# A change to a kernel

A Trainium2 kernel in Tile. Each change is traced through the code before it is run; then its result is given, and at the end why.

## The inputs

From the reference program:

~~~python
D_MODEL = 2048
BATCH = 1
SEQ = 512
DEPTH = 1
DEC_BATCH = 1
DEC_SEQ = 64
PAST_LEN = 512
CHUNK = 64
N_HEADS = 8
HEAD_DIM = 128
ATTN_W = N_HEADS * HEAD_DIM
CONV_GROUPS = 8
CONV_CH = D_MODEL - ATTN_W
CONV_WIDTH = 3
IN_COLS = 3 * ATTN_W + 3 * CONV_CH
D_FF = ((8 * D_MODEL + 3 * 256 - 1) // (3 * 256)) * 256
QBLOCK = 128
EPS = 1e-6
kernel_name = "stick_breaking_shortconv_hybrid_stream_step"
_drawn_inputs = setup_inputs
def setup_inputs(seed: int = 0) -> dict:
    key = jax.random.key(seed)
    ks = jax.random.split(key, 20)
    f32 = jnp.float32
    nrm = lambda k, shape, s: jax.random.normal(k, shape, f32) * s
    return {
        "x_prompt": nrm(ks[0], (BATCH, SEQ, D_MODEL), 1.0),
        "x_sample": nrm(ks[1], (DEC_BATCH, DEC_SEQ, D_MODEL), 1.0),
        "cache_k": nrm(ks[2], (DEPTH, DEC_BATCH, PAST_LEN, N_HEADS, HEAD_DIM), 1.0),
        "cache_v": nrm(ks[3], (DEPTH, DEC_BATCH, PAST_LEN, N_HEADS, HEAD_DIM), 1.0),
        "state_conv": nrm(ks[4], (DEPTH, DEC_BATCH, CONV_WIDTH - 1, CONV_CH), 1.0),
        "g_norm1": 1.0 + nrm(ks[5], (DEPTH, D_MODEL), 0.01),
        "w_in": nrm(ks[6], (DEPTH, D_MODEL, IN_COLS), D_MODEL ** -0.5),
        "g_q": 1.0 + nrm(ks[7], (DEPTH, HEAD_DIM), 0.01),
        "g_k": 1.0 + nrm(ks[8], (DEPTH, HEAD_DIM), 0.01),
        "conv_w": nrm(ks[9], (DEPTH, CONV_WIDTH, CONV_CH), CONV_WIDTH ** -0.5),
        "g_attn_out": 1.0 + nrm(ks[10], (DEPTH, ATTN_W), 0.01),
        "g_conv_out": 1.0 + nrm(ks[11], (DEPTH, CONV_CH), 0.01),
        "w_out": nrm(ks[12], (DEPTH, D_MODEL, D_MODEL), D_MODEL ** -0.5),
        "g_norm2": 1.0 + nrm(ks[13], (DEPTH, D_MODEL), 0.01),
        "w_gate": nrm(ks[14], (DEPTH, D_MODEL, D_FF), D_MODEL ** -0.5),
        "w_up": nrm(ks[15], (DEPTH, D_MODEL, D_FF), D_MODEL ** -0.5),
        "w_down": nrm(ks[16], (DEPTH, D_FF, D_MODEL), D_FF ** -0.5),
    }
def setup_inputs(seed=0):
    import zlib
    import numpy as np
    out = dict(_drawn_inputs(seed))
    spreads = {}
    factors = {'g_norm1': 3.739,
     'g_q': 8.0,
     'g_k': 5.404,
     'g_attn_out': 47.129,
     'g_conv_out': 43.536,
     'g_norm2': 31.593,
     'state_conv': 3.977}
    for name, (base, spread) in spreads.items():
        noise = np.random.default_rng([zlib.crc32(name.encode()), seed]).standard_normal(out[name].shape)
        drawn = base * np.exp(spread * noise) if base else spread * noise
        out[name] = __import__('jax').numpy.asarray(drawn.astype(out[name].dtype))
    for name, factor in factors.items():
        out[name] = (out[name] * factor).astype(out[name].dtype)
    return out
~~~

## The kernel

This version passes the check below.

~~~python
import heapq
import math
from contextlib import ExitStack
import concourse.bass as bass
import concourse.tile as tile
from concourse import mybir
from concourse.masks import make_identity
from concourse._compat import with_exitstack
F32 = mybir.dt.float32
F32R = mybir.dt.float32r
AF = mybir.ActivationFunctionType
ALU = mybir.AluOpType
PSUM = bass.MemoryType.PSUM
P = 128
TP = 512
TS = 64
T = TP + TS
HALF = T // 2
HALVES = ((0, HALF), (HALF, T))
D = 2048
KD = D // P
NH = 8
AW = NH * P
NG = 8
CW = NG * P
FF = 5632
NFF = FF // P
CH = 4
EPS = 1e-6
NEG = -1.0e30
QB = TP // P
class Pipeline:
    def __init__(self):
        self.now, self.seq, self.heap = 0, 0, []
    def spawn(self, gen, delay=0):
        self.seq += 1
        heapq.heappush(self.heap, (self.now + delay, self.seq, gen))
    def run_due(self):
        while self.heap and self.heap[0][0] <= self.now:
            gen = heapq.heappop(self.heap)[2]
            try:
                self.spawn(gen, next(gen))
            except StopIteration:
                pass
    def tick(self):
        self.now += 1
        self.run_due()
    def flush(self):
        while self.heap:
            self.now = max(self.now, self.heap[0][0])
            self.run_due()
@with_exitstack
def tile_hybrid_stream_step(
    ctx: ExitStack,
    tc: tile.TileContext,
    x_prompt, x_sample, cache_k, cache_v, state_conv, g_norm1, w_in, g_q, g_k, conv_w,
    g_attn_out, g_conv_out, w_out, g_norm2, w_gate, w_up, w_down,
    y_prompt, y_sample, k_prompt, v_prompt, conv_prompt, k_sample, v_sample, conv_sample,
):
    nc = tc.nc
    mm = nc.tensor.matmul
    xp, xs = x_prompt[0], x_sample[0]
    ck, cv = cache_k[0, 0], cache_v[0, 0]
    w_in, w_out, w_gate, w_up, w_down = w_in[0], w_out[0], w_gate[0], w_up[0], w_down[0]
    yp, ys = y_prompt[0], y_sample[0]
    kp, vp, ks, vs = k_prompt[0, 0], v_prompt[0, 0], k_sample[0, 0], v_sample[0, 0]
    ctx.enter_context(tc.manual_schedule(engines={mybir.EngineType.PE}))
    nc.scalar.preload_act_table_set("natural_log_exp_and_others")
    const = ctx.enter_context(tc.tile_pool(name="const", bufs=1, side="left"))
    wpool = ctx.enter_context(tc.tile_pool(name="wpool", bufs=2, side="left"))
    rpool = ctx.enter_context(tc.tile_pool(name="rpool", bufs=1, side="left"))
    tmp = ctx.enter_context(tc.tile_pool(name="tmp", bufs=2, side="left"))
    xt_dram = tc.dram_tile([KD, P, T], F32, name="xt_dram")
    ps_pj = ctx.enter_context(tc.tile_pool(name="ps_pj", bufs=3, space=PSUM))
    specs = []
    def col_chunk(w, col):
        specs.append((w[:, col : col + P].rearrange("(k p) c -> p k c", p=P), KD, P))
    for h in range(NH):
        for j in range(3):
            col_chunk(w_in, j * AW + h * P)
    for g in range(NG):
        for j in (1, 2, 0):
            col_chunk(w_in, 3 * AW + j * CW + g * P)
    for half in range(2):
        for c in range(D // 256):
            specs.append((w_out[half * AW : (half + 1) * AW, c * 256 : (c + 1) * 256]
                          .rearrange("(k p) c -> p k c", p=P), NH, 256))
    def down_specs(c):
        for d in range(D // 512):
            specs.append((w_down[c * CH * P : (c + 1) * CH * P, d * 512 : (d + 1) * 512]
                          .rearrange("(k p) c -> p k c", p=P), CH, 512))
    NCHK = NFF // CH
    ff_order = []
    for c in range(NCHK):
        for j in range(CH):
            ff_order.append(("gu", c * CH + j))
            if j == 0 and c > 0:
                ff_order.append(("down", c - 1))
    ff_order.append(("down", NCHK - 1))
    for kind, i in ff_order:
        if kind == "gu":
            col_chunk(w_gate, i * P)
            col_chunk(w_up, i * P)
        else:
            down_specs(i)
    ready = []
    def weight_tiles(i):
        src, nk, ncol = specs[i]
        raw = wpool.tile([P, 2048], F32, tag="raw", name=f"raw{i}")
        hi = wpool.tile([P, 2048], F32R, tag="whi", name=f"whi{i}")
        lo = wpool.tile([P, 2048], F32R, tag="wlo", name=f"wlo{i}")
        ready.append((hi.rearrange("p (k c) -> p k c", k=nk), lo.rearrange("p (k c) -> p k c", k=nk)))
        return raw, hi, lo, raw.rearrange("p (k c) -> p k c", k=nk), src
    def weight_parts(raw, hi, lo, a, b, lo_eng):
        nc.scalar.copy(out=hi[:, a:b], in_=raw[:, a:b])
        lo_eng.tensor_tensor(out=lo[:, a:b], in0=raw[:, a:b], in1=hi[:, a:b].bitcast(F32), op=ALU.subtract)
    def emit_weight(i):
        raw, hi, lo, raw3, src = weight_tiles(i)
        nc.sync.dma_start(out=raw3, in_=src)
        for a in (0, 1024):
            weight_parts(raw, hi, lo, a, a + 1024, nc.vector)
    pos = [0]
    def next_weight():
        i = pos[0]
        pos[0] += 1
        while len(ready) < min(i + 2, len(specs)):
            emit_weight(len(ready))
        out = ready[i]
        ready[i] = None
        return out
    pipe = Pipeline()
    def step(ps, whi, wlo, csl, xhi, xlo, k, nk, a, b):
        for n, (w_, x_) in enumerate(((whi, xhi), (wlo, xhi), (whi, xlo))):
            mm(ps, w_[:, k, csl], x_[:, k, a:b], start=(k == 0 and n == 0), stop=(k == nk - 1 and n == 2))
    def product(ps, whi, wlo, csl, xhi, xlo, nk, a, b):
        for k in range(nk):
            step(ps, whi, wlo, csl, xhi, xlo, k, nk, a, b)
            pipe.tick()
    def split(hi, lo, src, lo_eng=None):
        nc.scalar.copy(out=hi, in_=src)
        (lo_eng or nc.vector).tensor_tensor(out=lo, in0=src, in1=hi.bitcast(F32), op=ALU.subtract)
    ident = const.tile([P, P], F32, name="ident")
    make_identity(nc, ident)
    onef = const.tile([P, P], F32, name="onef")
    nc.vector.memset(onef, 1.0)
    oner = const.tile([P, P], F32R, name="oner")
    nc.vector.tensor_copy(oner, onef)
    neg1r = const.tile([P, P], F32R, name="neg1r")
    nc.vector.tensor_scalar(out=neg1r, in0=onef, scalar1=-1.0, scalar2=None, op0=ALU.mult)
    neg1f = const.tile([P, P], F32, name="neg1f")
    nc.vector.memset(neg1f, -1.0)
    trif = const.tile([P, P], F32, name="trif")
    nc.gpsimd.affine_select(out=trif, in_=neg1f, compare_op=ALU.is_ge, fill=0.0, base=0,
                            pattern=[[-1, P]], channel_multiplier=1)
    trir = const.tile([P, P], F32R, name="trir")
    nc.vector.tensor_copy(trir, trif)
    m01 = const.tile([P, P], F32, name="m01")
    nc.gpsimd.affine_select(out=m01, in_=onef, compare_op=ALU.is_ge, fill=0.0, base=-1,
                            pattern=[[1, P]], channel_multiplier=-1)
    mneg = const.tile([P, P], F32, name="mneg")
    nc.vector.tensor_scalar(out=mneg, in0=m01, scalar1=-NEG, scalar2=NEG, op0=ALU.mult, op1=ALU.add)
    s01 = const.tile([P, TS], F32, name="s01")
    nc.gpsimd.affine_select(out=s01, in_=onef[:, :TS], compare_op=ALU.is_ge, fill=0.0, base=TS - 1,
                            pattern=[[1, TS]], channel_multiplier=-1)
    nc.gpsimd.memset(s01[:TS, :], 0.0)
    sneg = const.tile([P, TS], F32, name="sneg")
    nc.vector.tensor_scalar(out=sneg, in0=s01, scalar1=-NEG, scalar2=NEG, op0=ALU.mult, op1=ALU.add)
    ps_z = tc.alloc_tile_pool(name="ps_z", bufs=1, space=PSUM)
    def misc(name):
        return ps_z.tile([P, 512], F32, tag="misc", name=name, bufs=2)
    rows = {}
    def load_vectors():
        r0 = 0
        for name, ap, n in (("gq", g_q[0], 1), ("gk", g_k[0], 1),
                            ("ga", g_attn_out[0], NH), ("gc", g_conv_out[0], NG),
                            ("cw", conv_w[0].rearrange("w d -> (w d)"), 3 * NG),
                            ("st", state_conv[0, 0].rearrange("w d -> (w d)"), 2 * NG), ("g2", g_norm2[0], KD)):
            rows[name] = r0
            nc.sync.dma_start(out=vraw[r0 : r0 + n, :], in_=ap.rearrange("(r c) -> r c", c=P))
            r0 += n
    g1c = const.tile([P, KD], F32, name="g1c")
    vec = const.tile([P, P], F32, name="vec")
    gqs = const.tile([P, 1], F32, name="gqs")
    def turn_vectors():
        ps = misc("ps_vec")
        nc.tensor.transpose(ps[:, :P], vraw, ident)
        nc.vector.tensor_copy(vec, ps[:, :P])
        nc.vector.tensor_scalar(out=gqs, in0=vec[:, rows["gq"] : rows["gq"] + 1], scalar1=1.0 / math.sqrt(P),
                                scalar2=None, op0=ALU.mult)
    epst = const.tile([P, 5], F32, name="epst")
    nc.vector.memset(epst, EPS)
    nhalf = const.tile([P, 5], F32, name="nhalf")
    nc.vector.memset(nhalf, -0.5)
    def col(name, i=0):
        return vec[:, rows[name] + i : rows[name] + i + 1]
    xpool = tc.alloc_tile_pool(name="xpool", bufs=1, side="right")
    xhi = xpool.tile([P, KD, T], F32R, name="xhi")
    xlo = xpool.tile([P, KD, T], F32R, name="xlo")
    apool = tc.alloc_tile_pool(name="apool", bufs=1, side="left")
    o_attn = apool.tile([P, NH, T], F32, name="o_attn")
    hpool = tc.alloc_tile_pool(name="hpool", bufs=1, side="left")
    vraw = hpool.tile([P, P], F32, name="vraw")
    nc.vector.memset(vraw, 0.0)
    g1raw = hpool.tile([KD, P], F32, name="g1raw")
    R1 = rpool.tile([P, T], F32, tag="R", name="R1", bufs=2)
    XCH = ((0, 1), (1, 2), (2, 4), (4, 6), (6, 8), (8, 12), (12, 16))
    SCH = ((0, 4), (4, 8), (8, 16))
    ssx = rpool.tile([P, 5, len(XCH)], F32, name="ssx")
    nc.vector.memset(ssx, 1.0)
    nc.vector.memset(ssx[:, 4, :], 0.0)
    nc.vector.memset(ssx[TS:, 4, :], 1.0)
    xin, xsn = {}, {}
    def load_x(c):
        k0, k1 = XCH[c]
        xin[c] = hpool.tile([P, 4, (k1 - k0) * P], F32, name=f"xin{c}")
        nc.sync.dma_start(out=xin[c], in_=xp[:, k0 * P : k1 * P].rearrange("(i p) c -> p i c", p=P))
    def load_s(c):
        k0, k1 = SCH[c]
        xsn[c] = hpool.tile([TS, (k1 - k0) * P], F32, name=f"xsn{c}")
        nc.sync.dma_start(out=xsn[c], in_=xs[:, k0 * P : k1 * P])
    def turn_samples(c):
        k0, k1 = SCH[c]
        pss = misc(f"psx_s{c}")
        for k in range(k1 - k0):
            nc.tensor.transpose(pss[:, k * TS : (k + 1) * TS], xsn[c][:, k * P : (k + 1) * P], ident[:TS, :TS])
        return pss
    def turn_x(kt, c, k, sc, pss):
        psx = ps_z.tile([P, 512], F32, tag=f"z{kt % 3}", name=f"psx{kt}")
        for i in range(4):
            nc.tensor.transpose(psx[:, i * P : (i + 1) * P], xin[c][:, i, k * P : (k + 1) * P], ident)
        if kt < NH:
            st = o_attn[:, kt, :]
        elif kt < KD - 1:
            st = hpool.tile([P, T], F32, tag="st", name=f"st{kt}", bufs=7)
        else:
            st = rpool.tile([P, T], F32, tag="R", name=f"st{kt}", bufs=2)
        nc.scalar.copy(out=st[:, :TP], in_=psx)
        ks_ = kt - SCH[sc][0]
        nc.scalar.copy(out=st[:, TP:], in_=pss[:, ks_ * TS : (ks_ + 1) * TS])
        stores.append((kt, st))
        nc.vector.tensor_scalar(out=xhi[:, kt, :], in0=st, scalar1=g1c[:, kt : kt + 1], scalar2=None, op0=ALU.mult)
        nc.vector.scalar_tensor_tensor(out=xlo[:, kt, :], in0=st, scalar=g1c[:, kt : kt + 1],
                                       in1=xhi[:, kt, :].bitcast(F32), op0=ALU.mult, op1=ALU.subtract)
    squares = [(c, i) for c in range(len(XCH)) for i in range(4)] + [(c, 4) for c in range(len(SCH))]
    def square(c, i):
        src = xin[c][:, i, :] if i < 4 else xsn[c]
        r = src.shape[0]
        nc.scalar.activation(out=src, in_=src, func=AF.Square, accum_out=ssx[:r, i, c : c + 1])
    LAG = 3
    stores = []
    with tc.manual_schedule(engines={mybir.EngineType.Activation, mybir.EngineType.DVE, mybir.EngineType.SP}):
        raw, hi, lo, raw3, src = weight_tiles(0)
        w0h, w0l = ready[0]
        def load_w0(q):
            nc.sync.dma_start(out=raw3[:, 4 * q : 4 * q + 4, :], in_=src[:, 4 * q : 4 * q + 4, :])
        load_x(0)
        load_s(0)
        nc.sync.dma_start(out=g1raw, in_=g_norm1[0].rearrange("(r c) -> r c", c=P))
        load_x(1)
        load_w0(0)
        load_x(2)
        load_x(3)
        load_s(1)
        load_w0(1)
        load_x(4)
        load_s(2)
        load_x(5)
        load_w0(2)
        load_x(6)
        load_w0(3)
        w1 = weight_tiles(1)
        nc.sync.dma_start(out=w1[3], in_=w1[4])
        q0ps = [ps_pj.tile([P, HALF], F32, tag="pj", name="pj") for _ in HALVES]
        for kt in range(KD + LAG):
            if kt == 14:
                load_vectors()
            if kt == KD - 1:
                for kt_, st in stores:
                    nc.sync.dma_start(out=xt_dram[kt_], in_=st)
                stores.clear()
            for sc, (k0, k1) in enumerate(SCH):
                if kt == k0:
                    pss, psc = turn_samples(sc), sc
            if kt == 0:
                psg = misc("ps_g1")
                nc.tensor.transpose(psg[:, :KD], g1raw, ident[:KD, :KD])
                nc.vector.tensor_copy(out=g1c, in_=psg[:, :KD])
            for c, (k0, k1) in enumerate(XCH):
                if k0 <= kt < k1:
                    turn_x(kt, c, kt - k0, psc, pss)
            if kt in (0, 4, 8, 12):
                weight_parts(raw, hi, lo, kt * P, (kt + 4) * P, nc.gpsimd)
            if kt in (15, 16):
                weight_parts(*w1[:3], (kt - 15) * 1024, (kt - 14) * 1024, nc.gpsimd)
            if kt >= 4 and squares and XCH[squares[0][0]][1] <= kt:
                square(*squares.pop(0))
            if kt >= LAG:
                for ps, (a, b) in zip(q0ps, HALVES):
                    step(ps, w0h, w0l, slice(0, P), xhi, xlo, kt - LAG, KD, a, b)
        pos[0] = 1
        while squares:
            square(*squares.pop(0))
        nc.sync.dma_start(out=xt_dram[KD - 1], in_=stores[0][1])
        turn_vectors()
        ssr = rpool.tile([P, 5], F32, name="ssr")
        nc.vector.reduce_sum(out=ssr, in_=ssx, axis=mybir.AxisListType.X)
        nc.vector.tensor_scalar(out=ssr, in0=ssr, scalar1=1.0 / D, scalar2=EPS, op0=ALU.mult, op1=ALU.add)
        rst = rpool.tile([P, 5], F32, name="rst")
        nc.gpsimd.tensor_tensor(out=rst, in0=ssr, in1=nhalf, op=ALU.pow)
    def row_scale():
        psr = misc("ps_r1")
        psr2 = misc("ps_r1s")
        for i in range(5):
            n = P if i < 4 else TS
            dst = psr[:, i * P : (i + 1) * P] if i < 4 else psr2[:, :TS]
            mm(dst, onef[:n, :], dg[:n, i, :n], start=True, stop=True)
        nc.vector.tensor_copy(R1[:, :TP], psr)
        nc.vector.tensor_copy(R1[:, TP:], psr2[:, :TS])
    hpool.release()
    def rsqrt_mean(dst, src, n, width):
        ms = tmp.tile([P, HALF], F32, tag="ms", name="ms", bufs=1)[:, :width]
        y = tmp.tile([P, HALF], F32, tag="y", name="y")[:, :width]
        t = tmp.tile([P, HALF], F32, tag="t", name="t", bufs=1)[:, :width]
        nc.vector.tensor_scalar(out=ms, in0=src, scalar1=1.0 / n, scalar2=EPS, op0=ALU.mult, op1=ALU.add)
        nc.scalar.activation(out=y, in_=ms, func=AF.Ln)
        nc.scalar.activation(out=y, in_=y, func=AF.Exp, scale=-0.5)
        nc.vector.tensor_tensor(out=t, in0=y, in1=y, op=ALU.mult)
        nc.vector.scalar_tensor_tensor(out=t, in0=t, scalar=-0.5, in1=ms, op0=ALU.mult, op1=ALU.mult)
        nc.vector.scalar_tensor_tensor(out=dst, in0=t, scalar=1.5, in1=y, op0=ALU.add, op1=ALU.mult)
    def channel_sums(src_hi, src_lo, a, b, name):
        ps = misc(name)[:, : b - a]
        mm(ps, oner, src_hi, start=True, stop=False)
        mm(ps, oner, src_lo, start=False, stop=True)
        return ps
    UW = T + 4
    cpool = tc.alloc_tile_pool(name="cpool", bufs=1, side="left")
    t1 = tc.alloc_tile_pool(name="t1", bufs=1, side="left")
    dg = t1.tile([P, 5, P], F32, tag="vtok", name="dg")
    for i in range(5):
        n = P if i < 4 else TS
        nc.vector.tensor_scalar(out=dg[:n, i, :n], in0=ident[:n, :n], scalar1=rst[:n, i : i + 1], scalar2=None,
                                op0=ALU.mult)
    def project(evac, banks=(None, None), defer=None):
        whi, wlo = next_weight()
        for bank, (a, b) in zip(banks, HALVES):
            if bank:
                ps = ps_z.tile([P, 512], F32, tag=bank, name="pjz")[:, :HALF]
            else:
                ps = ps_pj.tile([P, HALF], F32, tag="pj", name="pj")
            product(ps, whi, wlo, slice(0, P), xhi, xlo, KD, a, b)
            if defer is None:
                evac(ps, a, b)
            else:
                defer.append((evac, ps, a, b))
    lags = [0]
    def norm_evac(name, gcol, dst_f, dst_hi, dst_lo, first, after=None):
        E = t1.tile([P, T], F32, tag="E", name=f"E{name}", bufs=2)
        def rest(a, b, sh, sl):
            if first:
                lags[0] += 5
            yield 12 + lags[0] if first else 12
            ss = channel_sums(sh, sl, a, b, "ss")
            r = tmp.tile([P, HALF], F32, tag="r", name="r")
            rsqrt_mean(r, ss, P, HALF)
            nc.vector.scalar_tensor_tensor(out=dst_f[:, a:b], in0=E[:, a:b], scalar=gcol, in1=r,
                                           op0=ALU.mult, op1=ALU.mult)
            e = min(b, TP)
            split(dst_hi[:, a:e], dst_lo[:, a:e], dst_f[:, a:e])
            if after and b == T:
                pipe.spawn(after)
        def evac(ps, a, b):
            nc.vector.tensor_tensor(out=E[:, a:b], in0=ps, in1=R1[:, a:b], op=ALU.mult)
            sq = tmp.tile([P, HALF], F32, tag="sq", name="sq")
            sh = tmp.tile([P, HALF], F32R, tag="sh", name="sh")
            sl = tmp.tile([P, HALF], F32R, tag="sl", name="sl")
            nc.scalar.activation(out=sq, in_=E[:, a:b], func=AF.Square)
            split(sh, sl, sq)
            pipe.spawn(rest(a, b, sh, sl))
        return evac
    def to_tokens(src, name, dst):
        pa = misc(f"{name}a")
        for i in range(4):
            nc.tensor.transpose(pa[:, i * P : (i + 1) * P], src[:, i * P : (i + 1) * P], ident)
        nc.vector.tensor_copy(out=dst[:, 0:4, :].rearrange("p i c -> p (i c)"), in_=pa)
        yield 8
        pb = misc(f"{name}b")
        nc.tensor.transpose(pb[:, :P], src[:, T - P : T], ident)
        nc.scalar.copy(out=dst[:, 4, :], in_=pb[:, :P])
    def softplus(dst, ps, scratch):
        nc.scalar.activation(out=scratch, in_=ps, func=AF.Abs)
        nc.scalar.activation(out=scratch, in_=scratch, func=AF.Exp, scale=-1.0)
        nc.scalar.activation(out=scratch, in_=scratch, func=AF.Ln, bias=1.0)
        nc.vector.scalar_tensor_tensor(out=dst, in0=ps, scalar=0.0, in1=scratch, op0=ALU.max, op1=ALU.add)
    kw = dict(start=False, skip_group_check=True)
    def attend(h, st):
        qf, qh, ql, kf, kh, kl, kcT, cV = (st[n] for n in ("qf", "qh", "ql", "kf", "kh", "kl", "kcT", "cV"))
        yield 15
        z = [ps_z.tile([P, 512], F32, tag=f"z{i}", name=f"z{i}") for i in range(3)]
        zb = [z[0], z[1][:, :384], z[2][:, :256], z[2][:, 256:384]]
        pr = [t1.tile([P, (T, 384, 384)[i]], F32, tag=f"pr{i}", name=f"pr{i}") for i in range(3)]
        pb = [pr[0][:, :512], pr[1], pr[2][:, :256], pr[2][:, 256:384]]
        ph = [t1.tile([P, (T, 384, 256)[i]], F32R, tag=f"ph{i}", name=f"ph{i}") for i in range(3)]
        pl = [t1.tile([P, (T, 384, 256)[i]], F32R, tag=f"pl{i}", name=f"pl{i}") for i in range(3)]
        width = (512, 384, 256)
        full = (512, 384, 384)
        def scores(i):
            kk, q0 = slice(i * P, (i + 1) * P), i * P
            if i == 3:
                mm(zb[i], kf[:, kk], qf[:, q0:TP], stop=False, **kw)
                return
            for n, (a_, b_) in enumerate(((kh, qh), (kl, qh), (kh, ql))):
                mm(zb[i], a_[:, kk], b_[:, q0:TP], start=(n == 0), stop=False, skip_group_check=True)
        for b in (2, 1, 0):
            parts = (2, 3) if b == 2 else (b,)
            w = full[b]
            for i in parts:
                scores(i)
            softplus(pr[b][:, :w], z[b][:, :w], pr[b][:, :w])
            for i in parts:
                nc.gpsimd.tensor_tensor(out=pb[i][:, :P], in0=pb[i][:, :P], in1=m01, op=ALU.mult)
            split(ph[b][:, : width[b]], pl[b][:, : width[b]], pr[b][:, : width[b]])
            if b == 2:
                nc.gpsimd.tensor_tensor(out=pb[2][:, P:], in0=pb[2][:, P:], in1=pb[3], op=ALU.add)
                s1h = t1.tile([P, 256], F32R, tag="s1h", name="s1h")
                s1l = t1.tile([P, 256], F32R, tag="s1l", name="s1l")
                split(s1h, s1l, pb[2])
            if b == 1:
                nc.gpsimd.tensor_tensor(out=pb[1][:, P:], in0=pb[1][:, P:], in1=pb[2], op=ALU.add)
                s0h = t1.tile([P, 384], F32R, tag="s0h", name="s0h")
                s0l = t1.tile([P, 384], F32R, tag="s0l", name="s0l")
                split(s0h, s0l, pb[1])
        zs = misc("zs")
        for b in (4, 3, 2, 1, 0):
            lk = kf[:, T - P : T] if b == 4 else kcT[:, b * P : (b + 1) * P]
            mm(zs[:, b * TS : b * TS + P], lk, qf[:, T - P : T], start=True, stop=True, skip_group_check=True)
        zc = t1.tile([P, 320], F32, tag="zc", name="zc")
        nc.scalar.copy(out=zc, in_=zs[:, TS : TS + 320])
        yield 2
        ktok = t1.tile([P, 5, P], F32, tag="ktok", name="ktok")
        yield from to_tokens(kf, "kt", ktok)
        nc.sync.dma_start(out=kp[:, h, :].rearrange("(i p) d -> p i d", p=P), in_=ktok[:, 0:4, :])
        nc.sync.dma_start(out=ks[:, h, :], in_=ktok[TS:, 4, :])
        def weights(b):
            for i in ((2, 3) if b == 2 else (b,)):
                nc.vector.scalar_tensor_tensor(out=zb[i][:, :P], in0=zb[i][:, :P], scalar=0.0, in1=mneg,
                                               op0=ALU.min, op1=ALU.add)
            nc.scalar.activation(out=pr[b][:, : full[b]], in_=z[b][:, : full[b]], func=AF.Exp)
            split(ph[b][:, : width[b]], pl[b][:, : width[b]], pr[b][:, : width[b]])
        yield 18
        mm(zb[3], trif, pb[3], stop=False, **kw)
        mm(zb[2][:, P:], neg1f, pb[3], stop=False, **kw)
        mm(zb[2], trir, ph[2], stop=False, **kw)
        mm(zb[2], trir, pl[2], stop=True, **kw)
        weights(2)
        yield 5
        mm(zb[1], trir, ph[1], stop=False, **kw)
        mm(zb[1], trir, pl[1], stop=False, **kw)
        mm(zb[1][:, P:], neg1r, s1h, stop=False, **kw)
        mm(zb[1][:, P:], neg1r, s1l, stop=True, **kw)
        weights(1)
        yield 5
        mm(zb[0], trir, ph[0][:, :TP], stop=False, **kw)
        mm(zb[0], trir, pl[0][:, :TP], stop=False, **kw)
        mm(zb[0][:, P:], neg1r, s0h, stop=False, **kw)
        mm(zb[0][:, P:], neg1r, s0l, stop=True, **kw)
        weights(0)
        yield 16
        vtok, vh, vl = st["vtok"], st["vh"], st["vl"]
        po = misc("po")
        mm(po[:, 384:512], vtok[:, 3, :], pb[3], start=True, stop=False, skip_group_check=True)
        for i in (2, 1, 0):
            for n, (a_, b_) in enumerate(((vh, ph[i]), (vl, ph[i]), (vh, pl[i]))):
                mm(po[:, i * P : 512], a_[:, i, :], b_[:, : 512 - i * P], stop=(i == 0 and n == 2), **kw)
        nc.scalar.copy(out=o_attn[:, h, :TP], in_=po)
        sp = t1.tile([P, T], F32, tag="pr0", name="sp")
        softplus(sp[:, :320], zc, sp[:, :320])
        nc.gpsimd.tensor_tensor(out=sp[:, 256:320], in0=sp[:, 256:320], in1=s01, op=ALU.mult)
        sh = t1.tile([P, T], F32R, tag="ph0", name="sph")
        sl = t1.tile([P, T], F32R, tag="pl0", name="spl")
        sums = sp[:, 320:]
        nc.gpsimd.tensor_copy(sums[:, 192:256], sp[:, 256:320])
        for b in (2, 1, 0):
            nc.gpsimd.tensor_tensor(out=sums[:, b * TS : (b + 1) * TS], in0=sums[:, (b + 1) * TS : (b + 2) * TS],
                                    in1=sp[:, (b + 1) * TS : (b + 2) * TS], op=ALU.add)
        split(sh, sl, sp)
        yield 18
        cz = misc("cz")
        mm(cz[:, :320], trir, sh[:, :320], start=True, stop=False, skip_group_check=True)
        mm(cz[:, :320], trir, sl[:, :320], stop=False, **kw)
        mm(cz[:, :256], neg1r, sh[:, 320:], stop=False, **kw)
        mm(cz[:, :256], neg1r, sl[:, 320:], stop=True, **kw)
        ws = t1.tile([P, 384], F32, tag="pr1", name="ws")
        nc.gpsimd.memset(ws[:, :TS], 0.0)
        nc.vector.tensor_tensor(out=ws[:, TS:], in0=cz[:, :320], in1=zc, op=ALU.add)
        nc.vector.scalar_tensor_tensor(out=ws[:, 320:], in0=ws[:, 320:], scalar=0.0, in1=sneg,
                                       op0=ALU.min, op1=ALU.add)
        nc.scalar.activation(out=ws[:, TS:], in_=ws[:, TS:], func=AF.Exp)
        yield 16
        os_ = misc("os")
        for b in range(5):
            lv = vtok[:, 4, :] if b == 4 else cV[:, b, :]
            mm(os_[:, :P], lv, ws[:, b * TS : b * TS + P], start=(b == 0), stop=(b == 4))
        nc.scalar.copy(out=o_attn[:, h, TP:], in_=os_[:, TS:P])
    def values(h, st, Ev):
        yield 5
        vtok = t1.tile([P, 5, P], F32, tag="vtok", name="vtok")
        yield from to_tokens(Ev, "vt", vtok)
        nc.sync.dma_start(out=vp[:, h, :].rearrange("(i p) d -> p i d", p=P), in_=vtok[:, 0:4, :])
        nc.sync.dma_start(out=vs[:, h, :], in_=vtok[TS:, 4, :])
        vh = t1.tile([P, 3, P], F32R, tag="vh", name="vh")
        vl = t1.tile([P, 3, P], F32R, tag="vl", name="vl")
        split(vh, vl, vtok[:, 0:3, :])
        st.update(vtok=vtok, vh=vh, vl=vl)
    def keys_cached(st):
        yield 20
        kc = misc("kc")
        for i in range(4):
            nc.tensor.transpose(kc[:, i * P : (i + 1) * P], st["cK"][:, i, :], ident)
        st["kcT"] = t1.tile([P, TP], F32, tag="kcT", name="kcT")
        nc.scalar.copy(out=st["kcT"], in_=kc)
    def head(h):
        st = {}
        st["cK"] = t1.tile([P, 4, P], F32, tag="cK", name="cK")
        st["cV"] = t1.tile([P, 4, P], F32, tag="cV", name="cV", bufs=2)
        nc.sync.dma_start(out=st["cK"], in_=ck[:, h, :].rearrange("(i p) d -> p i d", p=P))
        nc.sync.dma_start(out=st["cV"], in_=cv[:, h, :].rearrange("(i p) d -> p i d", p=P))
        for n in ("q", "k"):
            st[n + "f"] = t1.tile([P, T], F32, tag=n + "f", name=n + "f")
            st[n + "h"] = t1.tile([P, TP], F32R, tag=n + "h", name=n + "h")
            st[n + "l"] = t1.tile([P, TP], F32R, tag=n + "l", name=n + "l")
        q_evac = norm_evac("q", gqs, st["qf"], st["qh"], st["ql"], h == 0)
        k_evac = norm_evac("k", col("gk"), st["kf"], st["kh"], st["kl"], h == 0, after=attend(h, st))
        pipe.spawn(keys_cached(st))
        if h == 0:
            waiting = [(q_evac, ps, a, b) for ps, (a, b) in zip(q0ps, HALVES)]
            project(k_evac, (None, "z1"), waiting)
            row_scale()
            for evac, ps, a, b in waiting:
                evac(ps, a, b)
        else:
            project(q_evac)
            project(k_evac)
        Ev = t1.tile([P, T], F32, tag="E", name="Ev", bufs=2)
        def v_evac(ps, a, b):
            nc.vector.tensor_tensor(out=Ev[:, a:b], in0=ps, in1=R1[:, a:b], op=ALU.mult)
        project(v_evac, ("z2", None) if h == 0 else (None, None))
        pipe.spawn(values(h, st, Ev))
    for h in range(NH):
        head(h)
    cstate = rpool.tile([P, 2, 2, NG], F32, name="cstate")
    bt = {}
    def open_b():
        pipe.flush()
        t1.release()
        bt["pool"] = bpool = tc.alloc_tile_pool(name="bpool", bufs=1, side="left")
        bt["oc"] = bpool.tile([P, NG, T], F32, name="o_conv")
        bt["ah"] = bpool.tile([P, NH, T], F32R, name="mixa_hi")
        bt["al"] = bpool.tile([P, NH, T], F32R, name="mixa_lo")
    def make_mix(src, gname, hi, lo, rows_of):
        R = rpool.tile([P, T], F32, tag="R", name=f"R{gname}", bufs=2)
        for a, b in HALVES:
            acc = tmp.tile([P, HALF], F32, tag="acc", name="acc", bufs=1)
            for i in range(8):
                sq = acc if i == 0 else tmp.tile([P, HALF], F32, tag="sq", name="sqg")
                nc.scalar.activation(out=sq, in_=src[:, i, a:b], func=AF.Square)
                if i:
                    nc.gpsimd.tensor_tensor(out=acc, in0=acc, in1=sq, op=ALU.add)
            sh = tmp.tile([P, HALF], F32R, tag="sh", name="shg")
            sl = tmp.tile([P, HALF], F32R, tag="sl", name="slg")
            split(sh, sl, acc)
            yield rows_of
            ss = channel_sums(sh, sl, a, b, "ssg")
            rsqrt_mean(R[:, a:b], ss, 8 * P, HALF)
        for i in range(8):
            for a, b in HALVES:
                m = tmp.tile([P, HALF], F32, tag="r", name="m")
                nc.vector.scalar_tensor_tensor(out=m, in0=src[:, i, a:b], scalar=col(gname, i), in1=R[:, a:b],
                                               op0=ALU.mult, op1=ALU.mult)
                split(hi[:, i, a:b], lo[:, i, a:b], m)
            yield 2
    def conv_group(g):
        gates = []
        def evac_gc(ps, a, b):
            t = tmp.tile([P, HALF], F32, tag="sq", name="gcr")
            nc.vector.tensor_tensor(out=t, in0=ps, in1=R1[:, a:b], op=ALU.mult)
            nc.vector.tensor_tensor(out=t, in0=t, in1=R1[:, a:b], op=ALU.mult)
            gates.append(t)
        project(evac_gc)
        u = cpool.tile([P, UW], F32, tag="u", name="u")
        c = cpool.tile([P, UW - 2], F32, tag="c", name="c")
        nc.gpsimd.memset(u[:, 0:2], 0.0)
        for r in range(2):
            nc.gpsimd.tensor_copy(u[:, TP + 2 + r : TP + 3 + r], col("st", r * NG + g))
        def evac_hc(ps, a, b):
            t = gates[0] if a == 0 else gates[1]
            e = min(b, TP)
            nc.vector.tensor_tensor(out=u[:, a + 2 : e + 2], in0=ps[:, : e - a], in1=t[:, : e - a], op=ALU.mult)
            if b > TP:
                nc.vector.tensor_tensor(out=u[:, TP + 4 :], in0=ps[:, e - a :], in1=t[:, e - a :], op=ALU.mult)
        project(evac_hc)
        nc.gpsimd.tensor_copy(cstate[:, 0, :, g], u[:, TP : TP + 2])
        nc.gpsimd.tensor_copy(cstate[:, 1, :, g], u[:, UW - 2 : UW])
        nc.scalar.activation(out=c, in_=u[:, 0 : UW - 2], func=AF.Copy, scale=col("cw", g))
        for r in (1, 2):
            nc.vector.scalar_tensor_tensor(out=c, in0=u[:, r : UW - 2 + r], scalar=col("cw", r * NG + g), in1=c,
                                           op0=ALU.mult, op1=ALU.add)
        def evac_gb(ps, a, b):
            if not bt:
                open_b()
            o_conv = bt["oc"]
            t = tmp.tile([P, HALF], F32, tag="y", name="gbr")
            nc.vector.tensor_tensor(out=t, in0=ps, in1=R1[:, a:b], op=ALU.mult)
            e = min(b, TP)
            nc.vector.tensor_tensor(out=o_conv[:, g, a:e], in0=t[:, : e - a], in1=c[:, a:e], op=ALU.mult)
            if b > TP:
                nc.vector.tensor_tensor(out=o_conv[:, g, TP:], in0=t[:, e - a :], in1=c[:, TP + 2 :], op=ALU.mult)
        project(evac_gb)
    for g in range(NG):
        conv_group(g)
        if g == 1:
            pipe.spawn(make_mix(o_attn, "ga", bt["ah"], bt["al"], 30))
    pipe.flush()
    def state_out():
        yield 6
        pst = misc("ps_state")
        nc.tensor.transpose(pst[:32, :P], cstate.rearrange("p a r g -> p (a r g)"), ident)
        cst = rpool.tile([32, P], F32, name="cst")
        nc.scalar.copy(out=cst, in_=pst[:32, :P])
        nc.sync.dma_start(out=conv_prompt[0, 0].rearrange("r (g c) -> (r g) c", c=P), in_=cst[:16, :])
        nc.sync.dma_start(out=conv_sample[0, 0].rearrange("r (g c) -> (r g) c", c=P), in_=cst[16:, :])
    xpool.release()
    ypool = tc.alloc_tile_pool(name="ypool", bufs=1, side="right")
    x2 = ypool.tile([P, KD, T], F32, name="x2")
    mpool = tc.alloc_tile_pool(name="mpool", bufs=1, side="right")
    mixc_hi = mpool.tile([P, NG, T], F32R, name="mixc_hi")
    mixc_lo = mpool.tile([P, NG, T], F32R, name="mixc_lo")
    for kt in range(KD):
        nc.sync.dma_start(out=x2[:, kt, :], in_=xt_dram[kt])
    def out_proj(mhi, mlo, after=None):
        for c in range(D // 256):
            whi, wlo = next_weight()
            for j in range(2):
                kt = 2 * c + j
                for a, b in HALVES:
                    ps = ps_pj.tile([P, HALF], F32, tag="pj", name="pjo")
                    product(ps, whi, wlo, slice(j * P, (j + 1) * P), mhi, mlo, 8, a, b)
                    nc.vector.tensor_tensor(out=x2[:, kt, a:b], in0=ps, in1=x2[:, kt, a:b], op=ALU.add)
                if after:
                    after(kt)
    pipe.spawn(state_out())
    pipe.spawn(make_mix(bt["oc"], "gc", mixc_hi, mixc_lo, 40))
    out_proj(bt["ah"], bt["al"])
    pipe.flush()
    bt["pool"].release()
    cpool.release()
    apool.release()
    h2pool = tc.alloc_tile_pool(name="h2pool", bufs=1, side="left")
    h2hi = h2pool.tile([P, KD, T], F32R, name="h2hi")
    h2lo = h2pool.tile([P, KD, T], F32R, name="h2lo")
    acc2 = [h2pool.tile([P, HALF], F32, name=f"acc2_{i}") for i in range(2)]
    def after_b2(kt):
        nc.scalar.activation(out=h2hi[:, kt, :], in_=x2[:, kt, :], func=AF.Copy, scale=col("g2", kt))
        nc.vector.scalar_tensor_tensor(out=h2lo[:, kt, :], in0=x2[:, kt, :], scalar=col("g2", kt),
                                       in1=h2hi[:, kt, :].bitcast(F32), op0=ALU.mult, op1=ALU.subtract)
        for i, (a, b) in enumerate(HALVES):
            if kt == 0:
                nc.scalar.activation(out=acc2[i], in_=x2[:, kt, a:b], func=AF.Square)
            else:
                sq = tmp.tile([P, HALF], F32, tag="sq", name="sq2")
                nc.scalar.activation(out=sq, in_=x2[:, kt, a:b], func=AF.Square)
                nc.gpsimd.tensor_tensor(out=acc2[i], in0=acc2[i], in1=sq, op=ALU.add)
    out_proj(mixc_hi, mixc_lo, after_b2)
    R2 = rpool.tile([P, T], F32, tag="R", name="R2", bufs=2)
    parts2 = []
    for i in range(2):
        sh = tmp.tile([P, HALF], F32R, tag="sh", name="sh2")
        sl = tmp.tile([P, HALF], F32R, tag="sl", name="sl2")
        split(sh, sl, acc2[i])
        parts2.append((sh, sl))
    def row_scale2():
        for i, (a, b) in enumerate(HALVES):
            ss = channel_sums(*parts2[i], a, b, "ss2")
            rsqrt_mean(R2[:, a:b], ss, D, HALF)
    mpool.release()
    fpool = tc.alloc_tile_pool(name="fpool", bufs=1, side="right")
    turn = [0]
    def ps_tile(name):
        turn[0] += 1
        if turn[0] % 2:
            return ps_pj.tile([P, HALF], F32, tag="pj", name=name)
        return ps_z.tile([P, 512], F32, tag=f"z{turn[0] // 2 % 3}", name=name)[:, :HALF]
    hts = {}
    def gate_up(ft):
        hh = fpool.tile([P, T], F32R, tag="hh", name=f"hh{ft}", bufs=6)
        hl = fpool.tile([P, T], F32R, tag="hl", name=f"hl{ft}", bufs=6)
        hts[ft] = (hh, hl)
        ss = []
        def gate_evac(ps, a, b):
            gt = tmp.tile([P, HALF], F32, tag="y", name="gt")
            s = tmp.tile([P, HALF], F32, tag="r", name="s")
            nc.vector.tensor_tensor(out=gt, in0=ps, in1=R2[:, a:b], op=ALU.mult)
            nc.scalar.activation(out=s, in_=gt, func=AF.Silu)
            ss.append(s)
        whi, wlo = next_weight()
        waiting = []
        for a, b in HALVES:
            ps = ps_tile("pg")
            product(ps, whi, wlo, slice(0, P), h2hi, h2lo, KD, a, b)
            waiting.append((ps, a, b))
            if ft == 0 and a == 0:
                continue
            if ft == 0:
                row_scale2()
            for args in waiting:
                gate_evac(*args)
            waiting = []
        whi, wlo = next_weight()
        for i, (a, b) in enumerate(HALVES):
            ps = ps_tile("pu")
            product(ps, whi, wlo, slice(0, P), h2hi, h2lo, KD, a, b)
            ut = tmp.tile([P, HALF], F32, tag="sq", name="ut")
            nc.vector.tensor_tensor(out=ut, in0=ps, in1=R2[:, a:b], op=ALU.mult)
            nc.vector.tensor_tensor(out=ut, in0=ut, in1=ss[i], op=ALU.mult)
            split(hh[:, a:b], hl[:, a:b], ut)
    obs = {}
    def store_y(kt, half):
        c, j = kt // 2, kt % 2
        js = slice(j * P, (j + 1) * P)
        alone = c == KD // 2 - 1
        cs = slice(kt * P, (kt + 1) * P) if alone else slice(c * 256, (c + 1) * 256)
        if half == 0 and j == 0:
            obs["p"] = fpool.tile([P, 4, 256], F32, tag="ob", name="ob", bufs=2)
            obs["s"] = fpool.tile([TS, 256], F32, tag="obs", name="obs", bufs=2)
        ob, os_ = obs["p"], obs["s"]
        yield 5
        po = misc("pot")
        for i in (0, 1):
            nc.tensor.transpose(po[:, i * P : (i + 1) * P], x2[:, kt, (2 * half + i) * P : (2 * half + i + 1) * P], ident)
        if half:
            po2 = misc("pot2")
            nc.tensor.transpose(po2[:TS, :P], x2[:, kt, TP:], ident)
        nc.vector.tensor_copy(out=ob[:, 2 * half : 2 * half + 2, js],
                              in_=po[:, :256].rearrange("p (i c) -> p i c", i=2))
        sel = js if alone else slice(0, 256)
        if alone or j:
            nc.sync.dma_start(out=yp[2 * half * P : (2 * half + 2) * P, cs].rearrange("(i p) c -> p i c", p=P),
                              in_=ob[:, 2 * half : 2 * half + 2, sel])
        if half:
            nc.scalar.copy(out=os_[:, js], in_=po2[:TS, :P])
            if alone or j:
                nc.scalar.dma_start(out=ys[:, cs], in_=os_[:, sel])
    def down(c):
        last = c == NCHK - 1
        for d in range(D // 512):
            whi, wlo = next_weight()
            pss = {}
            def part(j, i, f):
                kt = 4 * d + j
                cs = slice(j * P, (j + 1) * P)
                a, b = HALVES[i]
                if f == 0:
                    pss[j, i] = ps_tile("pd")
                hh, hl = hts[c * CH + f]
                for n, (w_, x_) in enumerate(((whi, hh), (wlo, hh), (whi, hl))):
                    mm(pss[j, i], w_[:, f, cs], x_[:, a:b], start=(f == 0 and n == 0), stop=(f == CH - 1 and n == 2))
                pipe.tick()
                if f == CH - 1:
                    nc.vector.tensor_tensor(out=x2[:, kt, a:b], in0=pss[j, i], in1=x2[:, kt, a:b], op=ALU.add)
                    if last:
                        pipe.spawn(store_y(kt, i))
            if d == 0:
                order = [(j, i, f) for f in range(CH) for j in (0, 1) for i in (0, 1)]
                order += [(j, i, f) for j in (2, 3) for i in (0, 1) for f in range(CH)]
            else:
                order = [(j, i, f) for j in range(4) for i in (0, 1) for f in range(CH)]
            for args in order:
                part(*args)
    for kind, i in ff_order:
        if kind == "gu":
            gate_up(i)
        else:
            down(i)
    pipe.flush()
    ps_z.release()
    fpool.release()
    ypool.release()
    h2pool.release()
_INS = ["x_prompt", "x_sample", "cache_k", "cache_v", "state_conv", "g_norm1", "w_in", "g_q", "g_k", "conv_w",
        "g_attn_out", "g_conv_out", "w_out", "g_norm2", "w_gate", "w_up", "w_down"]
_OUTS = [((1, 512, 2048), "float32"), ((1, 64, 2048), "float32"),
         ((1, 1, 512, 8, 128), "float32"), ((1, 1, 512, 8, 128), "float32"), ((1, 1, 2, 1024), "float32"),
         ((1, 1, 64, 8, 128), "float32"), ((1, 1, 64, 8, 128), "float32"), ((1, 1, 2, 1024), "float32")]
def kernel(**inputs):
    import numpy as _np
    import concourse.bacc as _bacc
    import concourse.tile as _tile
    from concourse import mybir as _mybir
    from concourse.bass_utils import run_bass_kernel_spmd as _run
    nc = _bacc.Bacc("TRN2", target_bir_lowering=False, num_devices=1, dynamic_dma_scratch_size=1024)
    arrays, args = {}, []
    for name in _INS:
        a = _np.ascontiguousarray(inputs[name])
        arrays[f"in_{name}_dram"] = a
        args.append(nc.dram_tensor(f"in_{name}_dram", a.shape, _mybir.dt.from_np(a.dtype), kind="ExternalInput").ap())
    for i, (shape, dtype) in enumerate(_OUTS):
        dt = _mybir.dt.from_np(_np.dtype(dtype))
        args.append(nc.dram_tensor(f"out_{i}_dram", shape, dt, kind="ExternalOutput").ap())
    with _tile.TileContext(nc) as tc:
        tile_hybrid_stream_step(tc, *args)
    r = _run(nc, [arrays], core_ids=[0])
    return tuple(r.results[0][f"out_{i}_dram"] for i in range(len(_OUTS)))
~~~

## The check

Each version is built for the chip and then run in the instruction-level simulator with its race detector on. The run must end, and the outputs must be finite and agree with the reference within bounds. A version can fail by a data race, a semaphore race, a deadlock, NaN or inf, wrong values, a read of memory that it has not written, or a refusal by the build. The simulator fills memory that was never written with NaN and refuses most reads of bytes that still belong to an earlier tile. Tile gives a tile its slot at its first write; tiles of one tag take their slots in the order in which the code first writes them, while other ready work may be reordered; a deadlock over slots is found when the kernel is built. The race detector takes semaphore waits and drains, with what follows from them, as order. Queue order serves between TensorE's matmuls and transposes, except in the row-tile case below; on another engine it does not order a compute instruction's write after an earlier compute instruction's read, whatever the distance. It also counts as data races, when nothing orders them, two engines on one PSUM bank and 32-partition quadrant, reads included; two matmuls from different row tiles of one tiling mode into one bank and quadrant; and two Pool instructions in which different Q7 cores both read or both write the same 16 partitions, the cores being counted from each operand's start partition. A wait on an engine's compute instruction covers its earlier compute instructions. Most reads of SBUF or PSUM bytes last written under another tensor's name are refused, padding included.

## Change 1, to the kernel above

~~~diff
--- before.py
+++ after.py
@@ -275,6 +275,8 @@
             if kt == 14:
                 load_vectors()
             if kt == KD - 1:
+                w2 = weight_tiles(2)
+                nc.sync.dma_start(out=w2[3], in_=w2[4])
                 for kt_, st in stores:
                     nc.sync.dma_start(out=xt_dram[kt_], in_=st)
                 stores.clear()
@@ -307,6 +309,8 @@
         nc.vector.tensor_scalar(out=ssr, in0=ssr, scalar1=1.0 / D, scalar2=EPS, op0=ALU.mult, op1=ALU.add)
         rst = rpool.tile([P, 5], F32, name="rst")
         nc.gpsimd.tensor_tensor(out=rst, in0=ssr, in1=nhalf, op=ALU.pow)
+    for a in (0, 1024):
+        weight_parts(*w2[:3], a, a + 1024, nc.vector)
     def row_scale():
         psr = misc("ps_r1")
         psr2 = misc("ps_r1s")
@@ -358,7 +362,7 @@
         def rest(a, b, sh, sl):
             if first:
                 lags[0] += 5
-            yield 12 + lags[0] if first else 12
+            yield 12 + lags[0] if first else 13
             ss = channel_sums(sh, sl, a, b, "ss")
             r = tmp.tile([P, HALF], F32, tag="r", name="r")
             rsqrt_mean(r, ss, P, HALF)
@@ -394,7 +398,7 @@
     kw = dict(start=False, skip_group_check=True)
     def attend(h, st):
         qf, qh, ql, kf, kh, kl, kcT, cV = (st[n] for n in ("qf", "qh", "ql", "kf", "kh", "kl", "kcT", "cV"))
-        yield 15
+        yield 15 + (10 if h == 0 else 0)
         z = [ps_z.tile([P, 512], F32, tag=f"z{i}", name=f"z{i}") for i in range(3)]
         zb = [z[0], z[1][:, :384], z[2][:, :256], z[2][:, 256:384]]
         pr = [t1.tile([P, (T, 384, 384)[i]], F32, tag=f"pr{i}", name=f"pr{i}") for i in range(3)]
~~~

### Trace

1. The diff, hunk by hunk.
   - At `kt == KD - 1`: `weight_tiles(2)` takes third tiles of wpool tags raw, whi and wlo (2 buffers each), and an SP DMA fills raw2.
   - After the manual block: `weight_parts` of w2 on ScalarE and VectorE, halves 0 and 1024.
   - `rest`: the delay for heads after the first goes from 12 to 13 ticks.
   - `attend`: the first delay for head 0 goes from 15 to 25. The later t1 tags (pr, ph, pl) and PSUM tags move with it.

2. Does raw2 find a slot? It follows raw0, whose last reads are the `weight_parts` at kt 12. Those need the loads of weight 0, which SP issued earlier. The stores behind the new DMA feed nothing that frees raw0, so SP moves on.

3. Do hi2 and lo2 find slots? They follow whi0 and wlo0, last read by the q0 matmuls at kt 18. No PE instruction before those needs w2. Each half of raw2 lies in the range the DMA fills (16 x 128 = 2048 columns). `hi` is written by ScalarE before VectorE subtracts it.

4. Is the ready list still in step? It holds entries 0, 1 and 2 when `pos[0] = 1`. The first `next_weight` wants 3 and emits none. The next has i = 2, emits weight 3 and returns `ready[2]`. No weight is emitted twice.

5. Ticks of head 0. `project(k_evac…)` makes 2 x 16 ticks, so now = 32. The four evacuations spawn `rest` at 32. They first run at 33 and, with lags 5, 10, 15 and 20, resume at 50, 55, 60 and 65. The v projection ends at 64. At 65 the last `rest` spawns `attend(0)`, which runs in the same `run_due` and yields 25. Its pieces then fall at: scores 90, key tokens 92 and 100, z2 118, z1 123, z0 128, po 144, cz 162, os 178. With the old delay of 15 these were ten ticks earlier, with cz at 152 and os at 168.

6. Ticks of head 1, which starts at 64. q runs to 96 and k to 128. The last k evacuation spawns `rest` at 128. It runs at 129, yields 13, and resumes at 142. `attend(1)` starts there, yields 15, and its scores come at 157; formerly 156. Then come 159, 167, z2 at 185 and z1 at 190.

7. Is qf(0) still safe? qf(1) is first written by the `rest` at 81 + 13 = 94. The scores and zs reads of qf(0) are at 90. kf(1) is written at 126, and kf(0) is last read at 100. Both hold.

8. Do the two heads' shared t1 tags cross? t1 has bufs=1. `ws = t1.tile([P, 384], F32, tag="pr1", name="ws")` of head 0 is first written at 162, by its memset. Head 1's pr1 is first written at 157, by `softplus(pr[b]…)` for b = 1. The code order is now pr1(1), then ws(0). In the old timing it was ws(0) at 152, then pr1(1) at 156, so this is a reversal.

9. Can pr1(1) be freed before ws(0) is needed? pr1(1) is written by Exp and last read by the `split` in `weights(1)` at tick 190. That Exp reads `z[1]` after the four z1 matmuls of tick 190. On PE, os(0) at tick 178 stands earlier: `mm(os_[:, :P], lv, ws[:, b * TS : b * TS + P]…)` reads ws(0). PE is under `tc.manual_schedule(engines={mybir.EngineType.PE})` for the whole kernel, so tick 190 cannot overtake tick 178. os(0) needs ws(0), ws(0) needs the slot of pr1(1), and pr1(1) needs matmuls behind os(0). The cycle closes.

10. Could ScalarE or VectorE reordering break it? Reordering elsewhere cannot move the PE matmuls, and the one slot goes to first writes in code order. The neighbouring tag ph0 does not close a cycle alone: sph(0) at 144 precedes ph0(1), is freed by cz at 162, and ph0(1) is wanted by PE only at 195.

11. Later heads: scores at 93 of a head and os at 181, 8 ticks before the next scores at 189, so the order there is kept. The fault lies between heads 0 and 1 only.

12. Weighing: the weight prefetch closes cleanly, while the pr1 cycle holds on every schedule and shows up in slot allocation. The forecast is a slot deadlock found at build, before any value is computed.

Verdict before the run: it deadlocks (chance of passing: 4 in 100).

### Result

The version deadlocked.

~~~text
DeadlockException: Deadlock detected!
Tile u_5614 (needed by I-5616, InstMemset from kernel.py::595) is waiting for a slot of tag 'u' (without tag= or offset=, a tile's tag is its name) of pool 'cpool' (bufs=1); all of that tag's slots are held by u_5212.
Tile cV_1505 (needed by I-1507, InstDMACopy from kernel.py::530) is waiting for a slot of tag 'cV' (without tag= or offset=, a tile's tag is its name) of pool 't1' (bufs=2); all of that tag's slots are held by cV_536, cV_847.
Tile cK_2111 (needed by I-2113, InstDMACopy from kernel.py::529) is waiting for a slot of tag 'cK' (without tag= or offset=, a tile's tag is its name) of pool 't1' (bufs=1); all of that tag's slots are held by cK_1504.
Tile ws_1536 (needed by I-1537, InstMemset from kernel.py::497) is waiting for a slot of tag 'pr1' of pool 't1' (bufs=1); all of that tag's slots are held by pr1_1429.
Tile zc_1485 (needed by I-1486, InstTensorCopy from kernel.py::441) is waiting for a slot of tag 'zc' (without tag= or offset=, a tile's tag is its name) of pool 't1' (bufs=1); all of that tag's slots are held by zc_1052.
Tile vta_1554 (needed by I-1555, InstMatmult from kernel.py::387) is waiting for a slot of tag 'misc' of pool 'ps_z' (bufs=2); all of that tag's slots are held by cz_1531, zs_1479.
Tile whi8_1715 (needed by I-1718, InstTensorCopy from kernel.py::115) is waiting for a slot of tag 'whi' of pool 'wpool' (bufs=2); all of that tag's slots are held by whi6_1286, whi7_1517.
Tile raw10_2123 (needed by I-2126, InstDMACopy from kernel.py::119) is waiting for a slot of tag 'raw' of pool 'wpool' (bufs=2); all of that tag's slots are held by raw8_1714, raw9_1901.
If the tiles on a line above must be live at the same time, raise bufs= for their tag or give some of them another tag.
  line 812, in kernel: with _tile.TileContext(nc) as tc:
~~~

## Why change 1 failed

Another version passed the same check. Against the failing version (the hunks that bear on the fault; 5 others are left out):

~~~diff
--- before.py
+++ after.py
@@ -361,7 +368,7 @@
         E = t1.tile([P, T], F32, tag="E", name=f"E{name}", bufs=2)
         def rest(a, b, sh, sl):
             if first:
-                lags[0] += 5
+                lags[0] += 3
             yield 12 + lags[0] if first else 13
             ss = channel_sums(sh, sl, a, b, "ss")
             r = tmp.tile([P, HALF], F32, tag="r", name="r")
@@ -398,7 +405,7 @@
     kw = dict(start=False, skip_group_check=True)
     def attend(h, st):
         qf, qh, ql, kf, kh, kl, kcT, cV = (st[n] for n in ("qf", "qh", "ql", "kf", "kh", "kl", "kcT", "cV"))
-        yield 15 + (10 if h == 0 else 0)
+        yield 15 + (4 if h == 0 else 0)
         z = [ps_z.tile([P, 512], F32, tag=f"z{i}", name=f"z{i}") for i in range(3)]
         zb = [z[0], z[1][:, :384], z[2][:, :256], z[2][:, 256:384]]
         pr = [t1.tile([P, (T, 384, 384)[i]], F32, tag=f"pr{i}", name=f"pr{i}") for i in range(3)]
~~~

The pool `t1` has bufs=1, and tag `pr1` serves both `pr1` of one head and `ws` of the head before. By the rule stated under the check, slots go to first writes in code order.

Change 1's `yield 15 + (10 if h == 0 else 0)` puts head 0's scores at tick 90 and its `cz` piece, with the memset of `ws`, at 162. Head 1's scores come at 157 (129 + 13 + 15), so its `pr1` is first written before that memset. The passing kernel had 152 against 156.

pr1_1429 is freed only by the `split` in `weights(1)` at tick 190, after that tick's z1 matmuls. PE, in manual order, likely stops earlier. At 166 vta_1554 needs a `misc` slot. cz_1531 waits for ws_1536 to be written, and zs_1479 waits for zc_1485. That tile wants the slot of zc_1052, whose last reader is the addition into `ws`. So everything hangs on `ws`, and the build stops.

In the repair `lags[0] += 3` ends head 0's last `rest` at 57, and `yield 15 + (4 if h == 0 else 0)` puts its scores at 76 and `ws` at 148, ahead of 157. Either line alone would do by count: 154 or 156 (not run). The order of first writes is truly restored, so this is a cure.

On a chip. The build stops while the instructions are being ordered, so no program exists and nothing reaches a chip.

The trace in hindsight. Steps 8 and 9 decided it: `ws` at 162 behind head 1's `pr1` at 157, whose release at 190 lies behind PE work that needs `ws`. The message's ws_1536 waiting on pr1_1429 confirms that reversal. The ticks 90, 162, 178, 157 and 190 all recount. The route in step 9 through the `os` matmuls at 178 is a valid cycle, but the message shows PE likely held sooner, at vta_1554 on tick 166, by two full `misc` slots. The trace did not look at `misc`, nor at `zc`, whose one slot head 1 wants at 157 while head 0 still reads it at 162. The result leaves the weight prefetch of steps 2 to 4 without a complaint of its own.

To carry over. When a delay in a software pipeline changes, recount the ticks at which two heads first write each one-buffer tag they share. A reversed pair deadlocks if the earlier holder is freed only behind work that waits for the later tile.
